# A change to a kernel

A Trainium2 kernel in raw Bass. Each change is traced through the code before it is run; then its result is given, and at the end why.

## The inputs

From the reference program:

~~~python
D_MODEL = 2048
BATCH = 1
SEQ = 256
DEPTH = 1
DEC_BATCH = 1
DEC_SEQ = 64
PAST_LEN = 256
CHUNK = 64
Q_BLOCK = 128
ATT_HEADS = 8
ATT_HD = 64
ATT_WIDTH = ATT_HEADS * 2 * ATT_HD
ROPE_DIM = ATT_HD // 4
ROPE_THETA = 500000.0
SSM_WIDTH = D_MODEL - ATT_WIDTH
SSM_P = 16
SSM_GROUPS = SSM_WIDTH // SSM_P
SSM_N = 64
DT_MIN = 0.001
DT_MAX = 0.1
IN_WIDTH = 3 * ATT_WIDTH + SSM_WIDTH
PEER_HEADS = 8
PEER_KEYS = 128
PEER_EXPERTS = PEER_KEYS * PEER_KEYS
PEER_QDIM = 256
PEER_HALF = PEER_QDIM // 2
PEER_TOPK = 16
PEER_BLOCK = 128
EPS = 1e-6
NEG_INF = -1e30
kernel_name = 'hymba_diffattn_s5_peer_stream_step'
~~~

The reference program's inputs, by name, type and shape:

~~~text
x_prompt: float32 [1, 256, 2048]
x_sample: float32 [1, 64, 2048]
cache_k: float32 [1, 1, 256, 8, 2, 64]
cache_v: float32 [1, 1, 256, 8, 128]
state_ssm_re: float32 [1, 1, 64, 64]
state_ssm_im: float32 [1, 1, 64, 64]
norm1_g: float32 [1, 2048]
w_in: float32 [1, 2048, 4096]
q_norm_g: float32 [1, 64]
k_norm_g: float32 [1, 64]
lambda_q1: float32 [1, 64]
lambda_k1: float32 [1, 64]
lambda_q2: float32 [1, 64]
lambda_k2: float32 [1, 64]
subln_g: float32 [1, 128]
ssm_a_re: float32 [1, 64, 64]
ssm_a_im: float32 [1, 64, 64]
ssm_log_dt: float32 [1, 64]
ssm_b_re: float32 [1, 64, 64, 16]
ssm_b_im: float32 [1, 64, 64, 16]
ssm_c_re: float32 [1, 64, 16, 64]
ssm_c_im: float32 [1, 64, 16, 64]
ssm_d: float32 [1, 1024]
w_glu: float32 [1, 1024, 1024]
b_glu: float32 [1, 1024]
w_out: float32 [1, 2048, 2048]
norm2_g: float32 [1, 2048]
w_peer_q: float32 [1, 2048, 2048]
peer_keys: float32 [1, 8, 2, 128, 128]
peer_u: float32 [1, 16384, 2048]
peer_v: float32 [1, 16384, 2048]
~~~

## The kernel

This version passes the check below. Parts that the changes do not touch are left out, as marked.

~~~python
import math
import numpy as np
import concourse.bass as bass
from concourse import mybir
from contextlib import ExitStack
F32 = mybir.dt.float32
F32R = mybir.dt.float32r
BF16 = mybir.dt.bfloat16
U32 = mybir.dt.uint32
I32 = mybir.dt.int32
ALU = mybir.AluOpType
ACT = mybir.ActivationFunctionType
AX = mybir.AxisListType
P = 128
D = 2048
T_PROMPT, T_SAMPLE = 256, 64
T = T_PROMPT + T_SAMPLE
TILES = [(0, 128), (128, 128), (256, 64)]
NT = len(TILES)
DC = D // P
COLS = 512
BLOCK = 2048
HEADS, HD = 8, 64
PAST = 256
SSM_W, SSM_P, GROUPS, SSM_N = 1024, 16, 64, 64
GP = GROUPS // 2
STEP = 8
CH_PROMPT, CH_SAMPLE = T_PROMPT // STEP, T_SAMPLE // STEP
CH = CH_PROMPT + CH_SAMPLE
PH, PK, TOPK = 8, 128, 16
HC = 2 * PH
EPS = 1e-6
LAM_INIT = 0.8 - 0.6 * math.exp(-0.3 * 0)
SLOTS = 4
SECTIONS = 4
SEC = PK // SECTIONS
TOK = T // SEC
LOW = -3.0e38
TWO_PI = (6.28125, 0.0019350051879882812, 3.0199159819e-07)
N_IN, N_GLU, N_OUT, N_PQ = 32, 4, 16, 16
B_IN, B_GLU = 0, N_IN
B_OUT = B_GLU + N_GLU
B_PQ = B_OUT + N_OUT
B_EXP = B_PQ + N_PQ
U_BLK, V_BLK = range(2)
def build(nc, io):
    ctx = ExitStack()
    def sb(name, shape, dt=F32):
        return ctx.enter_context(nc.sbuf_tensor(name, shape, dt))
    def sem(name):
        return ctx.enter_context(nc.semaphore(name))
    with ctx:
        ARENA = 43590
        ring = sb("ring", [P, SLOTS, BLOCK])
        ident = sb("ident", [P, P])
        iota = sb("iota", [P, PK])[:, :]
        with ExitStack() as front:
            arena = front.enter_context(nc.sbuf_tensor("arena", [P, ARENA], F32))
            small = front.enter_context(nc.sbuf_tensor("small", [P, 960], F32))
        with ExitStack() as front:
            xT = front.enter_context(nc.sbuf_tensor("xT", [P, DC, T], F32))[:, :, :]
        with ExitStack() as front:
            front.enter_context(nc.sbuf_tensor("arena_before_xn2T", [P, 12288], F32))
            xn2T = front.enter_context(nc.sbuf_tensor("xn2T", [P, DC, T], F32))[:, :, :]
            front.enter_context(nc.sbuf_tensor("arena_before_gates", [P, 23184 - 17408], F32))
            gates_T = front.enter_context(nc.sbuf_tensor("gates_T", [P, 2, T], F32))
        experts = sb("experts", [P, 28960])
        x_parts = sb("x_parts", [P, 2, DC, T], F32R)
        w_parts = sb("w_parts", [P, 4, 2, 512], F32R)
        h_parts = sb("h_parts", [P, 2, 2, T], F32R)
        psum = ctx.enter_context(nc.psum_tensor("psum", [P, 8, COLS], F32))
        used = [0]
        def stat(*dims):
            n = math.prod(dims)
            used[0] += n
            assert used[0] <= 960, used
            r = small[:, used[0] - n:used[0]]
            return r.rearrange("p (a b) -> p a b", a=dims[0]) if len(dims) == 2 else r
        def at(word, *dims):
            n = math.prod(dims)
            assert word + n <= ARENA, (word, dims)
            r = arena[:, word:word + n]
            if len(dims) == 2:
                return r.rearrange("p (a b) -> p a b", a=dims[0])
            if len(dims) == 3:
                return r.rearrange("p (a b c) -> p a b c", a=dims[0], b=dims[1])
            return r
        def spread(ap, *shape):
            return ap.broadcast_to(list(shape))
        g1, g2 = stat(DC), stat(DC)
# ... lines 91 to 104 left out
        WX = [at(17408, GP, 128), at(21504, GP, 128)]
        tmp_big = at(0, GP, 128)
        bbar = [at(4096, 512), at(4608, 512)]
        PWR, PWI = at(14336, 9, GP), at(14624, 9, GP)
# ... lines 109 to 113 left out
        AJR, AJI = at(28160, 8, GP), at(28416, 8, GP)
        CA = [at(29696, GP, 128), at(25600, GP, 128)]
# ... lines 116 to 128 left out
        X = at(0, STEP * 1024)
# ... lines 130 to 132 left out
        UG = at(8192, GROUPS, CH)
        FS = at(14336, CH, 2 * GP)
        WTs = at(42016, 2, 512)
        HP = at(0, CH + 2, 2 * GP)
        t1, t2 = at(16896, 2, 64), at(17024, 2, 64)
        HCt = at(2688, 2 * GP, CH)
        Y = at(17408, STEP * 1024)
# ... lines 140 to 149 left out
        eq_k = at(18432, PH * TOPK, TOPK)
        base = 24576
        sv, sif = at(base, NT * HC, TOPK), at(base + 768, NT * HC, TOPK)
        si = at(base + 1536, 4 * TOPK).bitcast(U32).rearrange("p (a b) -> p a b", a=4)
        fv = at(base + 1600, PH, TOPK)
        fp = at(base + 1728, 128).bitcast(U32).rearrange("p (a b) -> p a b", a=PH)
        pa_u, pb_u = at(base + 1856, 128).bitcast(U32), at(base + 1984, 128).bitcast(U32)
        pa, pb = at(base + 2112, PH, TOPK), at(base + 2240, PH, TOPK)
        gs = at(base + 2368, PH)
        gate, pick_i, pick_j = at(base + 2376, NT, 128), at(base + 2760, NT, 128), at(base + 3144, NT, 128)
        gT, grest = gates_T[:, 0, :], gates_T[:, 1, :]
        def ex(word, n, dt=F32):
            r = experts[:, word:word + n]
            return r if dt == F32 else r.bitcast(dt)
        H = ex(0, SEC * T).rearrange("p (i t) -> p i t", i=SEC)
        GM = ex(10240, SEC * T).rearrange("p (i t) -> p i t", i=SEC)
        acc = ex(20480, DC * T).rearrange("p (a b) -> p a b", a=DC)
        oneB = [ex(25600 + 640 * i, 640, BF16).rearrange("p (a b) -> p a b", a=TOK) for i in range(2)]
        oneA = [ex(26880 + 480 * i, 480, BF16).rearrange("p (a b) -> p a b", a=3) for i in range(2)]
        eqA = [ex(27840 + 160 * i, 160, BF16).rearrange("p (a b) -> p a b", a=TOK) for i in range(2)]
        iT, jT = ex(28160, 160, BF16), ex(28320, 160, BF16)
        gpart = ex(28480, 480, BF16).rearrange("p (a b) -> p a b", a=3)
        x3 = ex(0, NT * D).rearrange("p (a b) -> p a b", a=NT)
        def a_block(s):
            return B_EXP + 2 * SEC * s
        def b_block(s, half):
            return a_block(s) + SEC + half * SEC // 2
        def bank(b, n=COLS):
            return psum[:, b, 0:n]
        names = """consts x0 x1 x2 ssq var std rst xn tr1 xT x1_hi x1_lo mask ca c2
            slot0 slot1 slot2 slot3 in_mm in_out u_saved s5in
            lam_e lam s5dt s5exp s5sin s5w k7mm k7out k7st tz v_out k_out
            hvar hstd qk_ready qk_tr qkT  xg cache s_mm s_sm s_mx s_exp w_ready w_tr wT wT_part pv o_out
            ovar ostd o_ready x_in xs ug_tr ug wt_tr wt f_mm f_out hp hc h_out y_mm y_gl y_save y_in
            yT_tr y_hi y_lo glu_mm glu_b glu_s s_ready mix_tr mix_hi mix_lo x_re out_mm out_x bg
            ssq2 var2 std2 xn2 tr2 xn2T keys x_hi pq_mm qT sc_mm sc_out gmx gex picks pick_tr pickT
            x_lo w_hi w_lo w_used one eq gs_mm gs_out h_g e_w g_lo g_hi e_o e_acc x_sv x_bk fin_tr fin y_out dve act pool rec""".split()
        S = {n: sem(n) for n in names}
        class Chain:
            def __init__(self, eng, name):
                self.eng, self.sem, self.n = eng, S[name], 0
            def add(self, ins):
                self.n += 1
                ins.then_inc(self.sem, 1)
            def wait(self):
                self.eng.wait_ge(self.sem, self.n)
            def __call__(self, ins):
                self.add(ins)
                self.wait()
        block = ctx.enter_context(nc.Block())
        CONSTS = [(ident[:, :], io["ident"]), (g1, io["norm1_g"]), (g2, io["norm2_g"]),
# ... lines 201 to 207 left out
        ALL_CONSTS = 16 * len(CONSTS)
        @block.sync
        def _(sp):
            for n, (t0, r) in enumerate(TILES):
                sp.dma_start(x_tok[0:r, n, :], io["x"][t0:t0 + r, :]).then_inc(S[f"x{n}"], 16)
            def turn(source, first, base, i, free=True):
                for s in range(SLOTS):
                    src = io[source][bass.ds(i * SLOTS + (first + s), 1)].rearrange("o p n -> (o p) n")
                    if free:
                        sp.wait_ge(S["w_lo"], i * (4 * SLOTS) + 4 * (base + s - SLOTS + 1))
                    sp.dma_start(ring[:, s, :], src).then_inc(S[f"slot{s}"], 16)
            turn("w_in", 0, B_IN, 0, free=False)
# ... lines 220 to 264 left out
        def _(pool):
            for dst, src in S5IN:
                pool.dma_start(dst, src).then_inc(S["s5in"], 16)
            def low_parts(first, end):
                with pool.Fori(first // SLOTS, end // SLOTS) as i:
                    for k in range(SLOTS):
                        for q in range(4):
                            pool.wait_ge(S["w_hi"], i * (4 * SLOTS) + (4 * k + q + 1))
                            pool.tensor_tensor(w_parts[:, q, 1, :], ring[:, k, 512 * q:512 * (q + 1)], w_parts[:, q, 0, :].bitcast(F32),
                                               ALU.subtract).then_inc(S["w_lo"], 1)
# ... lines 275 to 279 left out
            def cols(ap):
                return ap.rearrange("p g (j n) -> p g j n", j=STEP)
            def steps(ap):
                return spread(ap.rearrange("p j g -> p g j").unsqueeze(3), *four)
            def chans(ap):
                return spread(ap.rearrange("p (g n) -> p g n", g=GP).unsqueeze(2), *four)
# ... lines 286 to 327 left out
        def _(act):
            chain = Chain(act, "act")
            for dst, src in CONSTS:
                act.dma_start(dst, src).then_inc(S["consts"], 16)
            for n, (t0, r) in enumerate(TILES):
                act.wait_ge(S[f"x{n}"], 16)
# ... lines 334 to 338 left out
            def high_rows(src, ready, hi_s):
                for m in range(12):
                    n, j = divmod(m, 4)
                    t0, r = TILES[n]
                    act.wait_ge(S[ready], m + 1)
                    act.activation(x_parts[:, 0, 4 * j:4 * j + 4, t0:t0 + r], src[:, 4 * j:4 * j + 4, t0:t0 + r],
                                   ACT.Copy).then_inc(S[hi_s], 1)
            def high(i, b, turn=SLOTS):
                k = b % SLOTS
                act.wait_ge(S[f"slot{k}"], i * (16 * turn // SLOTS) + 16 * (b // SLOTS + 1))
                for q in range(4):
                    if not (isinstance(i, int) and i == b == 0):
                        act.wait_ge(S["w_used"], i * (4 * turn) + (4 * b + q - 3))
                    act.activation(w_parts[:, q, 0, :], ring[:, k, 512 * q:512 * (q + 1)], ACT.Copy).then_inc(S["w_hi"], 1)
            high_rows(xT, "xT", "x1_hi")
            high(0, B_IN)
# ... lines 355 to 363 left out
            def evac_in(i, c2):
                for n, (t0, r) in enumerate(TILES):
                    dst = proj[0:r, bass.ds(i, 1), n, c2 * COLS:(c2 + 1) * COLS].rearrange("p o n -> p (o n)")
                    act.wait_ge(S["in_mm"], i * (2 * NT) + (c2 * NT + n + 1))
                    act.activation(dst, psum[0:r, 3 * c2 + n, :], ACT.Copy).then_inc(S["in_out"], 1)
            for b in range(1, 8):
                high(0, b)
# ... lines 371 to 391 left out
            for n, (t0, r) in enumerate(TILES):
                for j in range(4):
                    act.wait_ge(S["qk_tr"], 4 * n + j + 1)
                    act.activation(qkT[:, 4 * j:4 * j + 4, t0:t0 + r],
                                   bank((4 * n + j) % 8).rearrange("p (a b) -> p a b", a=4)[:, :, 0:r], ACT.Copy).then_inc(S["qkT"], 1)
            keys_of = [128, 256, 320]
            def weights_T(u):
                n, h = divmod(u, HEADS)
                r, kk = TILES[n][1], keys_of[n]
                act.wait_ge(S["w_tr"], u + 1)
                if u >= 2:
                    act.wait_ge(S["pv"], u - 1)
                full = kk // P
                src = bank(4 + u % 2).rearrange("p (a b) -> p a b", a=4)
                act.activation(wT[:, u % 2, 0:full, 0:r], src[:, 0:full, 0:r], ACT.Copy).then_inc(S["wT"], 1)
                if kk % P:
                    act.activation(wT[0:64, u % 2, full, 0:r], src[0:64, full, 0:r], ACT.Copy).then_inc(S["wT_part"], 1)
            for u in range(NT * HEADS):
                n, h = divmod(u, HEADS)
# ... lines 411 to 419 left out
            for k in range(8):
                act.wait_ge(S["ug_tr"], k + 1)
                act.activation(UG[:, 8 * k:8 * k + 8, :], bank(k, 320).rearrange("p (a b) -> p a b", a=8), ACT.Copy).then_inc(S["ug"], 1)
            for q in range(16):
                act.wait_ge(S["wt_tr"], q + 1)
                if q >= 2:
                    act.wait_ge(S["f_mm"], q - 1)
                act.activation(WTs[:, q % 2, :], bank(6 + q % 2), ACT.Copy).then_inc(S["wt"], 1)
                if q in (2, 5, 8):
                    n, r = q // 3, TILES[q // 3][1]
                    act.wait_ge(S["ovar"], n + 1)
                    act.activation(hv[0:r, 0:HEADS], hv[0:r, 0:HEADS], ACT.Sqrt).then_inc(S["ostd"], 1)
            for b in range(2):
                act.wait_ge(S["k7mm"], b + 1)
                act.activation(k7.rearrange("p (g c n) -> p c g n", c=2, n=SSM_P)[:, b],
                               bank(6 + b).rearrange("p (g n) -> p g n", g=GP), ACT.Copy).then_inc(S["k7out"], 1)
            for q in range(16):
                act.wait_ge(S["y_mm"], q + 1)
# ... lines 438 to 443 left out
            for n, (t0, r) in enumerate(TILES):
                for j in range(2):
                    act.wait_ge(S["yT_tr"], 2 * n + j + 1)
                    act.activation(x_parts[:, 0, 4 * j:4 * j + 4, t0:t0 + r],
                                   bank(2 * n + j).rearrange("p (a b) -> p a b", a=4)[:, :, 0:r], ACT.Copy).then_inc(S["y_hi"], 1)
            for b in range(1, N_GLU):
                high(0, B_GLU + b)
# ... lines 451 to 456 left out
            for n, (t0, r) in enumerate(TILES):
                for j in range(4):
                    act.wait_ge(S["mix_tr"], 4 * n + j + 1)
                    act.activation(x_parts[:, 0, 4 * j:4 * j + 4, t0:t0 + r],
                                   bank((4 * n + j) % 8).rearrange("p (a b) -> p a b", a=4)[:, :, 0:r], ACT.Copy).then_inc(S["mix_hi"], 1)
            for b in range(1, SLOTS):
                high(0, B_OUT + b)
# ... lines 464 to 475 left out
            def queries_out(c):
                act.wait_ge(S["w_used"], 4 * B_PQ + 16 * (c + 1))
                for k in range(4):
                    act.activation(qT[:, 4 * c + k, :], bank(4 * (c % 2) + k, T), ACT.Copy).then_inc(S["qT"], 1)
            def scores_out(c):
                for n, (t0, r) in enumerate(TILES):
                    act.wait_ge(S["sc_mm"], NT * c + n + 1)
                    act.activation(sc[0:r, n, COLS * c:COLS * (c + 1)], psum[0:r, 4 * (c % 2) + n, :], ACT.Copy).then_inc(S["sc_out"], 1)
            for b in range(N_PQ):
                if b:
                    high(0, B_PQ + b)
                if b and b % 4 == 0:
                    queries_out(b // 4 - 1)
                if b > 4 and b % 4 == 1:
                    scores_out(b // 4 - 1)
            high(0, a_block(0))
            queries_out(3)
            def gelu(s, i, k):
                act.wait_ge(S["w_used"], i * 16 + 4 * (a_block(s) + k + 1))
                act.activation(H[:, bass.ds(i * 4 + k, 1), :].rearrange("p o t -> p (o t)"), bank(k % 2, T),
                               ACT.Gelu_apprx_tanh).then_inc(S["h_g"], 1)
            def gates_out(s, i, k):
                dst = GM[:, :, bass.ds(i * (4 * TOK) + k * TOK, TOK)].rearrange("p i t -> p t i")
                act.wait_ge(S["gs_mm"], i * 4 + (SEC * s + k + 1))
                act.activation(dst, bank(2 + k % 2, TOK * SEC).rearrange("p (t i) -> p t i", t=TOK), ACT.Copy).then_inc(S["gs_out"], 1)
            def gates_out_two(i, k):
                dst = GM[:, :, bass.ds(i * (8 * TOK) + k * TOK, TOK)].rearrange("p i t -> p t i")
                act.wait_ge(S["gs_mm"], i * 8 + (k + 1))
                act.activation(dst, bank(2 + k % 2, TOK * SEC).rearrange("p (t i) -> p t i", t=TOK), ACT.Copy).then_inc(S["gs_out"], 1)
            act.wait_ge(S["x_sv"], 16 * NT)
            turns = SEC // SLOTS
            for s in range(SECTIONS):
                a, b0 = a_block(s), b_block(s, 0)
                if s:
                    act.wait_ge(S["e_w"], SEC * s)
                    act.wait_ge(S["g_lo"], 2 * SEC * s)
                def after(i, k):
                    gelu(s, i, k)
                    if s:
                        gates_out(s, i, k)
                for k in range(1, SLOTS):
                    high(0, a + k)
                    after(0, k - 1)
                    if s == 0 and k == 1:
                        scores_out(3)
                with act.Fori(1, turns // 2 if s == 0 else turns) as i:
                    for k in range(SLOTS):
                        high(i, a + k)
                        after(i + (-1 if k == 0 else 0), (k - 1) % SLOTS)
                if s == 0:
                    high(0, a + SEC // 2)
                    after(turns // 2 - 1, SLOTS - 1)
                    for n, (t0, r) in enumerate(TILES):
                        act.wait_ge(S["gmx"], n + 1)
                        act.activation(gate[0:r, n, :], gate[0:r, n, :], ACT.Exp).then_inc(S["gex"], 1)
                    def after_two(i, k):
                        gelu(0, i, SEC // 2 + k)
                        for e in range(2):
                            gates_out_two(i, 2 * k + e)
                    for k in range(1, SLOTS):
                        high(0, a + SEC // 2 + k)
                        after_two(0, k - 1)
                    with act.Fori(1, turns // 2) as i:
                        for k in range(SLOTS):
                            high(i, a + SEC // 2 + k)
                            after_two(i + (-1 if k == 0 else 0), (k - 1) % SLOTS)
                    high(0, b0)
                    after_two(turns // 2 - 1, SLOTS - 1)
                else:
                    high(0, b0)
                    after(turns - 1, SLOTS - 1)
                for k in range(1, SLOTS):
                    high(0, b0 + k)
                with act.Fori(1, turns) as i:
                    for k in range(SLOTS):
                        high(i, b0 + k)
                if s + 1 < SECTIONS:
                    high(0, a_block(s + 1))
        @block.vector
        def _(dve):
            chain = Chain(dve, "dve")
            def tt(out, a, b, op):
                return dve.tensor_tensor(out, a, b, op)
            def var_of(dst, src, n):
                return dve.tensor_scalar(dst, src, 1.0 / n, EPS, ALU.mult, ALU.add)
            def norm_rows(src, dst, ssq_s, var_s, std_s, xn_s):
                for n, (t0, r) in enumerate(TILES):
                    dve.wait_ge(S[ssq_s], n + 1)
                    var_of(var[0:r, n:n + 1], ssq[0:r, n:n + 1], D).then_inc(S[var_s], 1)
                for n, (t0, r) in enumerate(TILES):
                    dve.wait_ge(S[std_s], n + 1)
                    chain(dve.reciprocal(rstd[0:r, n:n + 1], var[0:r, n:n + 1]))
                    dve.tensor_scalar(dst[0:r, n, :], src[0:r, n, :], rstd[0:r, n:n + 1], None, ALU.mult).then_inc(S[xn_s], 1)
            def gain_out(dst, gain, tr_s, out_s):
                for n, (t0, r) in enumerate(TILES):
                    for j in range(4):
                        dve.wait_ge(S[tr_s], 4 * n + j + 1)
                        tt(dst[:, 4 * j:4 * j + 4, t0:t0 + r],
                           bank((4 * n + j) % 8).rearrange("p (a b) -> p a b", a=4)[:, :, 0:r],
                           spread(gain[:, 4 * j:4 * j + 4].unsqueeze(2), P, 4, r), ALU.mult).then_inc(S[out_s], 1)
            norm_rows(x_tok, x_tok, "ssq", "var", "std", "xn")
            dve.wait_ge(S["consts"], ALL_CONSTS)
            gain_out(xT, g1, "tr1", "xT")
            def low_rows(src_of, hi_s, lo_s, quads=4):
                for m in range(quads * NT):
                    n, j = divmod(m, quads)
                    t0, r = TILES[n]
                    dve.wait_ge(S[hi_s], m + 1)
                    part = (slice(None), slice(4 * j, 4 * j + 4), slice(t0, t0 + r))
                    tt(x_parts[:, 1][part], src_of(m, r, part), x_parts[:, 0][part].bitcast(F32), ALU.subtract).then_inc(S[lo_s], 1)
            def from_bank(m, r, part):
                return bank(m % 8).rearrange("p (a b) -> p a b", a=4)[:, :, 0:r]
            low_rows(lambda m, r, part: xT[part], "x1_hi", "x1_lo")
            chain(tt(lam_in[:, 0:2, :], lam_in[:, 0:2, :], lam_in[:, 2:4, :], ALU.mult))
            dve.tensor_reduce(lam2, lam_in[:, 0:2, :], AX.X, ALU.add).then_inc(S["lam_e"], 1)
            dve.wait_ge(S["lam"], 1)
            chain(tt(nlam, lam2[:, 1:2], lam2[:, 0:1], ALU.subtract))
# ... lines 593 to 627 left out
            def times(outr, outi, ar, ai, br, bi, tmp):
                chain(tt(outr, ar, br, ALU.mult))
                chain(tt(tmp, ai, bi, ALU.mult))
                chain(tt(outr, outr, tmp, ALU.subtract))
                chain(tt(outi, ar, bi, ALU.mult))
                chain(tt(tmp, ai, br, ALU.mult))
                chain(tt(outi, outi, tmp, ALU.add))
# ... lines 635 to 642 left out
            def per_channel(ap):
                return spread(ap.unsqueeze(2), P, GP, SSM_P)
            def grp(ap):
                return ap.rearrange("p (g n) -> p g n", g=GP)
# ... lines 647 to 649 left out
            def cols(ap):
                return ap.rearrange("p g (j n) -> p g j n", j=STEP)
            def steps(ap):
                return spread(ap.rearrange("p j g -> p g j").unsqueeze(3), *four)
            def chans(ap):
                return spread(grp(ap).unsqueeze(2), *four)
# ... lines 656 to 674 left out
                def per_head(ap):
                    return spread(ap[0:r, :].rearrange("p (k h) -> p k h", k=2).unsqueeze(3), *heads)
# ... lines 677 to 694 left out
            def head_out(u):
                n, h = divmod(u, HEADS)
                r = TILES[n][1]
                dve.wait_ge(S["pv"], u + 1)
                dve.tensor_copy(o_tok[0:r, n, 128 * h:128 * h + 128], psum[0:r, 6 + u % 2, 0:128]).then_inc(S["o_out"], 1)
            dve.wait_ge(S["mask"], 16)
            dve.wait_ge(S["k_out"], 16 * NT)
            units = NT * HEADS
            for u in range(units + 3):
                scores, weights = u < units, 1 <= u <= units
                if scores:
# ... lines 706 to 711 left out
                    if n < 2:
                        tt(dst, src, spread(mask[0:r, n:n + 1, 0:kk], r, 2, kk), ALU.add).then_inc(S["s_sm"], 1)
                    else:
                        dve.tensor_copy(dst, src).then_inc(S["s_sm"], 1)
                if u >= 3:
                    head_out(u - 3)
# ... lines 718 to 742 left out
            for n, (t0, r) in enumerate(TILES):
# ... lines 744 to 751 left out
                chain(tt(o, o, spread(hr[0:r, 0:HEADS].unsqueeze(2), r, HEADS, 2 * HD), ALU.mult))
                tt(o, o, spread(sub_g[0:r].unsqueeze(1), r, HEADS, 2 * HD), ALU.mult).then_inc(S["o_ready"], 1)
            dve.wait_ge(S["f_mm"], 16)
            for ri in range(2):
# ... lines 756 to 762 left out
            def chunk(i, old, new, add, k):
                a8rs, u1, u2 = spread(a8r.unsqueeze(1), P, k, 64), t1[:, 0:k, :], t2[:, 0:k, :]
                tt(u1, old, a8rs, ALU.mult).then_inc(S["rec"], 1)
                tt(u2[:, :, 0:GP], old[:, :, GP:], spread(a8n[:, 0:GP].unsqueeze(1), P, k, GP), ALU.mult).then_inc(S["rec"], 1)
                tt(u2[:, :, GP:], old[:, :, 0:GP], spread(a8n[:, GP:].unsqueeze(1), P, k, GP), ALU.mult).then_inc(S["rec"], 1)
                dve.wait_ge(S["rec"], i * 5 + 3)
                tt(u1, u1, u2, ALU.add).then_inc(S["rec"], 1)
                dve.wait_ge(S["rec"], i * 5 + 4)
                tt(new, u1, add, ALU.add).then_inc(S["rec"], 1)
                dve.wait_ge(S["rec"], i * 5 + 5)
# ... lines 773 to 783 left out
            for c in range(2):
                for n, (t0, r) in enumerate(TILES):
                    dve.wait_ge(S["glu_mm"], 3 * c + n + 1)
                    cc = slice(c * COLS, (c + 1) * COLS)
                    tt(z_tok[0:r, n, cc], psum[0:r, 3 * c + n, :], bglu[0:r, cc], ALU.add).then_inc(S["glu_b"], 1)
            dve.wait_ge(S["y_in"], 16 * NT)
            dve.wait_ge(S["glu_s"], 2 * NT)
# ... lines 791 to 794 left out
            for c in range(4):
                for n, (t0, r) in enumerate(TILES):
                    dve.wait_ge(S["out_mm"], 3 * c + n + 1)
                    xx = x2[0:r, n, c * COLS:(c + 1) * COLS]
                    tt(xx, psum[0:r, 3 * (c % 2) + n, :], xx, ALU.add).then_inc(S["out_x"], 1)
            norm_rows(x2, xn2, "ssq2", "var2", "std2", "xn2")
            gain_out(xn2T, g2, "tr2", "xn2T")
# ... lines 802 to 823 left out
            for n, (t0, r) in enumerate(TILES):
# ... lines 825 to 829 left out
                top16(r, lambda k: cand[0:r, k, :], lambda k: fv[0:r, k, :], lambda k: fp[0:r, k, :],
                      lambda k: cand2[0:r, k, :], PH)
                tt(gate[0:r, n, :].rearrange("p (h k) -> p h k", h=PH), fv[0:r], spread(fv[0:r, :, 0:1], r, PH, TOPK),
                   ALU.subtract).then_inc(S["gmx"], 1)
                fpu = fp[0:r].rearrange("p h k -> p (h k)")
                chain(dve.tensor_scalar(pa_u[0:r], fpu, 4, None, ALU.logical_shift_right))
                chain(dve.tensor_scalar(pb_u[0:r], fpu, 15, None, ALU.bitwise_and))
                for c, (pu, pf, pick) in enumerate(((pa_u, pa, pick_i), (pb_u, pb, pick_j))):
                    flat = pf[0:r].rearrange("p h k -> p (h k)")
                    chain(dve.tensor_copy(flat, pu[0:r]))
                    chain(tt(eq_k[0:r], spread(iota[0:r, 0:TOPK].unsqueeze(1), r, PH * TOPK, TOPK),
                             spread(flat.unsqueeze(2), r, PH * TOPK, TOPK), ALU.is_equal))
                    e4 = eq_k[0:r].rearrange("p (h k) a -> p h k a", h=PH)
                    chain(tt(e4, e4, spread(f4[:, :, c, :].unsqueeze(2), *four), ALU.mult))
                    chain(dve.tensor_reduce(pick[0:r, n, :], eq_k[0:r], AX.X, ALU.add))
            for n, (t0, r) in enumerate(TILES):
                dve.wait_ge(S["gex"], n + 1)
                g3 = gate[0:r, n, :].rearrange("p (h k) -> p h k", h=PH)
                chain(dve.tensor_reduce(gs[0:r], g3, AX.X, ALU.add))
                chain(dve.reciprocal(gs[0:r], gs[0:r]))
                tt(g3, g3, spread(gs[0:r].unsqueeze(2), r, PH, TOPK), ALU.mult).then_inc(S["picks"], 1)
                dve.wait_ge(S["picks"], n + 1)
            for n, (t0, r) in enumerate(TILES):
                dve.wait_ge(S["pick_tr"], n + 1)
                for k, dst in enumerate((gT, iT, jT)):
                    chain(dve.tensor_copy(dst[:, t0:t0 + r], psum[:, 4 + n, 128 * k:128 * k + r]))
            chain(dve.tensor_copy(gpart[:, 0, :], gT))
            chain(tt(grest, gT, gpart[:, 0, :], ALU.subtract))
            chain(dve.tensor_copy(gpart[:, 1, :], grest))
            chain(tt(grest, grest, gpart[:, 1, :], ALU.subtract))
            chain(dve.tensor_copy(gpart[:, 2, :], grest))
            def one_hots(s, i, k, free=True):
                tok = bass.ds(i * (4 * TOK) + k * TOK, TOK)
                base = SEC * s + k
                if free:
                    dve.wait_ge(S["gs_mm"], i * 4 + (base - 1))
                keys_i = iota[:, SEC * s:SEC * (s + 1)]
                tt(eqA[k % 2], spread(keys_i.unsqueeze(1), P, TOK, SEC), spread(iT[:, tok].unsqueeze(2), P, TOK, SEC),
                   ALU.is_equal).then_inc(S["eq"], 1)
                tt(oneB[k % 2], spread(iota.unsqueeze(1), P, TOK, PK), spread(jT[:, tok].unsqueeze(2), P, TOK, PK),
                   ALU.is_equal).then_inc(S["one"], 1)
                dve.wait_ge(S["eq"], i * 4 + (base + 1))
                tt(oneA[k % 2].rearrange("p c (t i) -> p c t i", t=TOK), spread(eqA[k % 2].unsqueeze(1), P, 3, TOK, SEC),
                   spread(gpart[:, :, tok].unsqueeze(3), P, 3, TOK, SEC), ALU.mult).then_inc(S["one"], 1)
            def parts(s, half, i, k, free=True):
                h = H[:, bass.ds(i * 8 + k, 1), :].rearrange("p o t -> p (o t)")
                hi, lo = h_parts[:, k % 2, 0, :], h_parts[:, k % 2, 1, :]
                done = SEC * (2 * s + half) + k + 1
                if half == 0:
                    g = GM[:, bass.ds(i * 8 + k, 1), :].rearrange("p o t -> p (o t)")
                    tt(h, h, g, ALU.mult).then_inc(S["e_w"], 1)
                    dve.wait_ge(S["e_w"], i * 8 + (SEC * s + k + 1))
                if free:
                    dve.wait_ge(S["w_used"], i * 16 + (4 * b_block(s, half) + 2 * (k - 1)))
                dve.tensor_scalar(hi, h, 1.0, None, ALU.mult).then_inc(S["g_hi"], 1)
                dve.wait_ge(S["g_hi"], i * 8 + done)
                tt(lo, h, hi.bitcast(F32), ALU.subtract).then_inc(S["g_lo"], 1)
            for s in range(SECTIONS):
                for k in range(4):
                    one_hots(s, 0, k, s or k >= 2)
                with dve.Fori(1, SEC // 4) as i:
                    for k in range(4):
                        one_hots(s, i, k)
                dve.wait_ge(S["gs_out"], SEC * (s + 1))
                dve.wait_ge(S["h_g"], SEC * (s + 1))
                for k in range(8):
                    parts(s, 0, 0, k, k >= 2)
                with dve.Fori(1, SEC // 8) as i:
                    for k in range(8):
                        parts(s, 0, i, k)
                for half in range(2):
                    if half == 0:
                        parts(s, 1, 0, 0)
                    for k in range(8):
                        if k % 4 == 3:
                            dve.wait_ge(S["w_used"], 4 * b_block(s, half) + 2 * SEC - 1 + k // 4)
                        else:
                            dve.wait_ge(S["e_o"], 6 * (2 * s + half) + k - k // 4 + 1)
                        a = acc[:, 8 * half + k, :]
                        if s == 0:
                            dve.tensor_copy(a, bank(k, T)).then_inc(S["e_acc"], 1)
                        else:
                            tt(a, bank(k, T), a, ALU.add).then_inc(S["e_acc"], 1)
                    if half == 0:
                        for k in range(1, 8):
# ... lines 915 to 919 left out
            for n, (t0, r) in enumerate(TILES):
                for j in range(4):
                    dve.wait_ge(S["fin_tr"], 4 * n + j + 1)
                    xx = x3[0:r, n, COLS * j:COLS * (j + 1)]
                    tt(xx, psum[0:r, (4 * n + j) % 8, :], xx, ALU.add).then_inc(S["fin"], 1)
        @block.tensor
        def _(pe):
            def transposes(src_of, ready, tr, out, quads, extra=0):
                for n, (t0, r) in enumerate(TILES):
                    pe.wait_ge(S[ready], n + 1)
                    for j in range(quads):
                        m = quads * n + j
                        if m >= 8:
                            pe.wait_ge(S[out], m - 7)
                        for k in range(4):
                            ins = pe.transpose(psum[:, m % 8, 128 * k:128 * k + r], src_of(n, r, 4 * j + k), ident[0:r, 0:r])
                        ins.then_inc(S[tr], 1)
            def dense(i, g0, per_chunk, chunks, mm, out, first=False):
                for c in range(chunks):
                    for dc in range(4 * per_chunk):
# ... lines 940 to 982 left out
            def key_blocks(n):
                return [min(P, keys_of[n] - a) for a in range(0, keys_of[n], P)]
            def weights_T(u):
                n, r, b = u // HEADS, TILES[u // HEADS][1], u % 2
                pe.wait_ge(S["w_ready"], u + 1)
                if u >= 2:
                    pe.wait_ge(S["wT"], u - 1)
                if u >= 2 * HEADS + 2:
                    pe.wait_ge(S["wT_part"], u - 2 * HEADS - 1)
                for k, w in enumerate(key_blocks(n)):
                    ins = pe.transpose(psum[0:w, 4 + b, 128 * k:128 * k + r], sm[0:r, b, 0, 128 * k:128 * k + w], ident[0:r, 0:r])
                ins.then_inc(S["w_tr"], 1)
# ... lines 995 to 1026 left out
            def state_matrices(q):
                if q >= 2:
                    pe.wait_ge(S["wt"], q - 1)
                for k in range(4):
                    ins = pe.transpose(psum[:, 6 + q % 2, 128 * k:128 * k + 128], WX[k % 2][:, 2 * q + k // 2, :], ident[:, :])
                ins.then_inc(S["wt_tr"], 1)
            def state_inputs(q):
                pe.wait_ge(S["wt"], q + 1)
                for k in range(8):
                    gp, ri, par = 2 * q + k // 4, (k // 2) % 2, k % 2
                    ins = pe.matmul(psum[64 * par:64 * par + 64, 3 * ri + gp // 12, CH * (gp % 12):CH * (gp % 12) + CH],
                                    WTs[:, q % 2, 128 * (2 * (k // 4) + ri) + 64 * par:128 * (2 * (k // 4) + ri) + 64 * par + 64],
                                    UG[:, 2 * gp + par, :], start=True, stop=True)
                ins.then_inc(S["f_mm"], 1)
# ... lines 1041 to 1088 left out
            def product(out, q, column, moving, start, stop):
                c = slice(column, column + 128)
                pe.matmul(out, w_parts[:, q, 0, c], moving(0), start=start, stop=False)
                pe.matmul(out, w_parts[:, q, 0, c], moving(1), start=False, stop=False)
                return pe.matmul(out, w_parts[:, q, 1, c], moving(0), start=False, stop=stop)
            def key_scores(c):
                pe.wait_ge(S["qT"], 4 * (c + 1))
                for n, (t0, r) in enumerate(TILES):
                    for j in range(4):
                        hc = 4 * c + j
                        ins = pe.matmul(psum[0:r, 4 * (c % 2) + n, 128 * j:128 * j + 128], qT[:, hc, t0:t0 + r],
                                        keys[:, 128 * hc:128 * (hc + 1)], start=True, stop=True)
                    ins.then_inc(S["sc_mm"], 1)
            pe.wait_ge(S["keys"], 16)
            for c in range(4):
                for b in range(4):
                    if c and b == 1:
                        key_scores(c - 1)
                    for q in range(4):
                        pe.wait_ge(S["w_lo"], 4 * B_PQ + 16 * c + 4 * b + q + 1)
                        for k in range(4):
                            if c >= 2 and b == q == k == 0:
                                pe.wait_ge(S["sc_out"], NT * (c - 1))
                            ins = product(psum[:, 4 * (c % 2) + k, 0:T], q, 128 * k, lambda p: x_parts[:, p, 4 * b + q, :],
                                          b == q == 0, b == q == 3)
                        ins.then_inc(S["w_used"], 1)
            pe.wait_ge(S["sc_out"], 3 * NT)
            def spread_gates(i, step, g, free=True):
                pe.wait_ge(S["one"], i * (2 * step) + 2 * (g + 1))
                if free:
                    pe.wait_ge(S["gs_out"], i * step + (g - 1))
                for t in range(TOK):
                    for c in range(3):
                        ins = pe.matmul(psum[:, 2 + g % 2, SEC * t:SEC * (t + 1)], oneB[g % 2][:, t, :],
                                        oneA[g % 2][:, c, SEC * t:SEC * (t + 1)], start=c == 0, stop=c == 2)
                ins.then_inc(S["gs_mm"], 1)
            for s in range(SECTIONS):
                def block_in(i, b, free=True):
                    if free:
                        pe.wait_ge(S["h_g"], i * 4 + (SEC * s + b - 1))
                    for q in range(4):
                        pe.wait_ge(S["w_lo"], i * 16 + (4 * (a_block(s) + b) + q + 1))
                        for d in range(4):
                            dc = 4 * q + d
                            ins = product(bank(b % 2, T), q, 128 * d, lambda p: x_parts[:, p, dc, :], dc == 0, dc == DC - 1)
                        ins.then_inc(S["w_used"], 1)
                if s == 0:
                    for b in range(SLOTS):
                        block_in(0, b, b >= 2)
                        if b == 0:
                            key_scores(3)
                    with pe.Fori(1, SEC // SLOTS // 2) as i:
                        for b in range(SLOTS):
                            block_in(i, b)
                    for n, (t0, r) in enumerate(TILES):
                        pe.wait_ge(S["picks"], n + 1)
                        for k, src in enumerate((gate, pick_i, pick_j)):
                            ins = pe.transpose(psum[:, 4 + n, 128 * k:128 * k + r], src[0:r, n, :], ident[0:r, 0:r])
                        ins.then_inc(S["pick_tr"], 1)
                    for b in range(SLOTS):
                        block_in(0, SEC // 2 + b)
                        for g in (2 * b, 2 * b + 1):
                            spread_gates(0, 8, g, g >= 2)
                    with pe.Fori(1, SEC // SLOTS // 2) as i:
                        for b in range(SLOTS):
                            block_in(i, SEC // 2 + b)
                            for g in (2 * b, 2 * b + 1):
                                spread_gates(i, 8, g)
                else:
                    pe.wait_ge(S["e_acc"], 16 * s - 4)
                    with pe.Fori(0, SEC // SLOTS) as i:
                        for b in range(SLOTS):
                            block_in(i, b)
                            spread_gates(i, 4, SEC * s + b)
                pe.wait_ge(S["gs_out"], SEC * (s + 1))
                for half in range(2):
                    def experts_out(i, first=False, last=False):
                        for k in range(SLOTS):
                            for q in range(4):
                                ii = q // 2
                                if q % 2 == 0:
                                    pe.wait_ge(S["g_lo"], i * 8 + (SEC * (2 * s + half) + 2 * k + ii + 1))
                                pe.wait_ge(S["w_lo"], i * 16 + (4 * (b_block(s, half) + k) + q + 1))
                                start, stop = first and k == ii == 0, last and k == 3 and ii == 1
                                for d in range(4):
                                    dd = 4 * (q % 2) + d
                                    if start and (s or half):
                                        pe.wait_ge(S["e_acc"], 8 * (2 * s + half - 1) + dd + 1)
                                    ins = product(bank(dd, T), q, 128 * d, lambda p: h_parts[:, ii, p, :], start, stop)
                                    if stop and d < 3:
                                        ins.then_inc(S["e_o"], 1)
                                ins.then_inc(S["w_used"], 1)
# ... lines 1181 to 1184 left out
            for n, (t0, r) in enumerate(TILES):
                for j in range(4):
                    m = 4 * n + j
                    if m == 0:
                        pe.wait_ge(S["e_acc"], 16 * SECTIONS)
                    if m >= 8:
                        pe.wait_ge(S["fin"], m - 7)
# ... lines 1192 to 1194 left out
def stream(w, order=None):
    rows, columns = w.shape
    b = w.reshape(rows // COLS, 4, P, columns // COLS, COLS).transpose(3, 0, 2, 1, 4)
    if order is not None:
        b = b[order]
    return np.ascontiguousarray(b.reshape(-1, P, BLOCK))
def states(a):
    a = a.reshape(GP, 2, SSM_N, *a.shape[2:])
    return np.ascontiguousarray(np.moveaxis(a, 0, 2).reshape(P, GP, *a.shape[3:]).reshape(P, -1))
def kernel(**inputs):
# ... lines 1205 to 1212 left out
    for n, (t0, r) in enumerate(TILES):
# ... lines 1214 to 1246 left out
    io = {k: nc.dram_tensor(f"in_{k}", v.shape, F32, kind="ExternalInput").ap() for k, v in arrays.items()}
    outs = {"y": (T, D), "k_all": (T, 1024), "v_all": (T, 1024), "states": (P, 2, 2 * GP)}
    for k, shape in outs.items():
        io[k] = nc.dram_tensor(f"out_{k}", shape, F32, kind="ExternalOutput").ap()
    for k, n in (("u_tmp", 1024), ("y_tmp", 1024), ("x_tmp", D)):
        io[k] = nc.dram_tensor(k, (T, n), F32, kind="Internal").ap()
# ... lines 1253 to 1260 left out
~~~

## The check

Each version is built for the chip and then run in the instruction-level simulator with its race detector on. The run must end, and the outputs must be finite and agree with the reference within bounds. A version can fail by a data race, a semaphore race, a deadlock, NaN or inf, wrong values, a read of memory that it has not written, or a refusal by the build. The simulator fills memory that was never written with NaN and refuses most reads of bytes that still belong to an earlier tile.

## Change 1, to the kernel above

~~~diff
--- before.py
+++ after.py
@@ -64,7 +64,7 @@
             xn2T = front.enter_context(nc.sbuf_tensor("xn2T", [P, DC, T], F32))[:, :, :]
             front.enter_context(nc.sbuf_tensor("arena_before_gates", [P, 23184 - 17408], F32))
             gates_T = front.enter_context(nc.sbuf_tensor("gates_T", [P, 2, T], F32))
-        experts = sb("experts", [P, 28960])
+        experts = sb("experts", [P, 29120])
         x_parts = sb("x_parts", [P, 2, DC, T], F32R)
         w_parts = sb("w_parts", [P, 4, 2, 512], F32R)
         h_parts = sb("h_parts", [P, 2, 2, T], F32R)
@@ -166,9 +166,10 @@
         acc = ex(20480, DC * T).rearrange("p (a b) -> p a b", a=DC)
         oneB = [ex(25600 + 640 * i, 640, BF16).rearrange("p (a b) -> p a b", a=TOK) for i in range(2)]
         oneA = [ex(26880 + 480 * i, 480, BF16).rearrange("p (a b) -> p a b", a=3) for i in range(2)]
-        eqA = [ex(27840 + 160 * i, 160, BF16).rearrange("p (a b) -> p a b", a=TOK) for i in range(2)]
-        iT, jT = ex(28160, 160, BF16), ex(28320, 160, BF16)
-        gpart = ex(28480, 480, BF16).rearrange("p (a b) -> p a b", a=3)
+        eqA = ex(27840, 160, BF16).rearrange("p (a b) -> p a b", a=TOK)
+        iT, jT = ex(28000, 160, BF16), ex(28160, 160, BF16)
+        gpart = ex(28320, 480, BF16).rearrange("p (a b) -> p a b", a=3)
+        gsum = ex(28800, TOK * SEC)
         x3 = ex(0, NT * D).rearrange("p (a b) -> p a b", a=NT)
         def a_block(s):
             return B_EXP + 2 * SEC * s
@@ -494,14 +495,6 @@
                 act.wait_ge(S["w_used"], i * 16 + 4 * (a_block(s) + k + 1))
                 act.activation(H[:, bass.ds(i * 4 + k, 1), :].rearrange("p o t -> p (o t)"), bank(k % 2, T),
                                ACT.Gelu_apprx_tanh).then_inc(S["h_g"], 1)
-            def gates_out(s, i, k):
-                dst = GM[:, :, bass.ds(i * (4 * TOK) + k * TOK, TOK)].rearrange("p i t -> p t i")
-                act.wait_ge(S["gs_mm"], i * 4 + (SEC * s + k + 1))
-                act.activation(dst, bank(2 + k % 2, TOK * SEC).rearrange("p (t i) -> p t i", t=TOK), ACT.Copy).then_inc(S["gs_out"], 1)
-            def gates_out_two(i, k):
-                dst = GM[:, :, bass.ds(i * (8 * TOK) + k * TOK, TOK)].rearrange("p i t -> p t i")
-                act.wait_ge(S["gs_mm"], i * 8 + (k + 1))
-                act.activation(dst, bank(2 + k % 2, TOK * SEC).rearrange("p (t i) -> p t i", t=TOK), ACT.Copy).then_inc(S["gs_out"], 1)
             act.wait_ge(S["x_sv"], 16 * NT)
             turns = SEC // SLOTS
             for s in range(SECTIONS):
@@ -509,41 +502,31 @@
                 if s:
                     act.wait_ge(S["e_w"], SEC * s)
                     act.wait_ge(S["g_lo"], 2 * SEC * s)
-                def after(i, k):
-                    gelu(s, i, k)
-                    if s:
-                        gates_out(s, i, k)
-                for k in range(1, SLOTS):
-                    high(0, a + k)
-                    after(0, k - 1)
-                    if s == 0 and k == 1:
-                        scores_out(3)
-                with act.Fori(1, turns // 2 if s == 0 else turns) as i:
-                    for k in range(SLOTS):
-                        high(i, a + k)
-                        after(i + (-1 if k == 0 else 0), (k - 1) % SLOTS)
+                def gelus(i, first, first_k=0):
+                    for k in range(first_k, SLOTS):
+                        high(i, a + first + k)
+                        gelu(s, i + (-1 if k == 0 else 0), first + (k - 1) % SLOTS)
+                high(0, a + 1)
+                gelu(s, 0, 0)
                 if s == 0:
+                    scores_out(3)
+                gelus(0, 0, 2)
+                if s == 0:
+                    with act.Fori(1, turns // 2) as i:
+                        gelus(i, 0)
                     high(0, a + SEC // 2)
-                    after(turns // 2 - 1, SLOTS - 1)
+                    gelu(0, 0, SEC // 2 - 1)
                     for n, (t0, r) in enumerate(TILES):
                         act.wait_ge(S["gmx"], n + 1)
                         act.activation(gate[0:r, n, :], gate[0:r, n, :], ACT.Exp).then_inc(S["gex"], 1)
-                    def after_two(i, k):
-                        gelu(0, i, SEC // 2 + k)
-                        for e in range(2):
-                            gates_out_two(i, 2 * k + e)
-                    for k in range(1, SLOTS):
-                        high(0, a + SEC // 2 + k)
-                        after_two(0, k - 1)
-                    with act.Fori(1, turns // 2) as i:
-                        for k in range(SLOTS):
-                            high(i, a + SEC // 2 + k)
-                            after_two(i + (-1 if k == 0 else 0), (k - 1) % SLOTS)
-                    high(0, b0)
-                    after_two(turns // 2 - 1, SLOTS - 1)
+                    gelus(0, SEC // 2, 1)
+                    with act.Fori(1 + turns // 2, turns) as i:
+                        gelus(i, 0)
                 else:
-                    high(0, b0)
-                    after(turns - 1, SLOTS - 1)
+                    with act.Fori(1, turns) as i:
+                        gelus(i, 0)
+                high(0, b0)
+                gelu(s, turns - 1, SLOTS - 1)
                 for k in range(1, SLOTS):
                     high(0, b0 + k)
                 with act.Fori(1, turns) as i:
@@ -849,8 +832,8 @@
                 chain(dve.reciprocal(gs[0:r], gs[0:r]))
                 tt(g3, g3, spread(gs[0:r].unsqueeze(2), r, PH, TOPK), ALU.mult).then_inc(S["picks"], 1)
                 dve.wait_ge(S["picks"], n + 1)
-            for n, (t0, r) in enumerate(TILES):
-                dve.wait_ge(S["pick_tr"], n + 1)
+            dve.wait_ge(S["pick_tr"], NT)
+            for n, (t0, r) in enumerate(TILES):
                 for k, dst in enumerate((gT, iT, jT)):
                     chain(dve.tensor_copy(dst[:, t0:t0 + r], psum[:, 4 + n, 128 * k:128 * k + r]))
             chain(dve.tensor_copy(gpart[:, 0, :], gT))
@@ -863,14 +846,25 @@
                 base = SEC * s + k
                 if free:
                     dve.wait_ge(S["gs_mm"], i * 4 + (base - 1))
+                if not (isinstance(i, int) and i == base == 0):
+                    dve.wait_ge(S["one"], i * 8 + 2 * base)
                 keys_i = iota[:, SEC * s:SEC * (s + 1)]
-                tt(eqA[k % 2], spread(keys_i.unsqueeze(1), P, TOK, SEC), spread(iT[:, tok].unsqueeze(2), P, TOK, SEC),
+                tt(eqA, spread(keys_i.unsqueeze(1), P, TOK, SEC), spread(iT[:, tok].unsqueeze(2), P, TOK, SEC),
                    ALU.is_equal).then_inc(S["eq"], 1)
                 tt(oneB[k % 2], spread(iota.unsqueeze(1), P, TOK, PK), spread(jT[:, tok].unsqueeze(2), P, TOK, PK),
                    ALU.is_equal).then_inc(S["one"], 1)
                 dve.wait_ge(S["eq"], i * 4 + (base + 1))
-                tt(oneA[k % 2].rearrange("p c (t i) -> p c t i", t=TOK), spread(eqA[k % 2].unsqueeze(1), P, 3, TOK, SEC),
+                tt(oneA[k % 2].rearrange("p c (t i) -> p c t i", t=TOK), spread(eqA.unsqueeze(1), P, 3, TOK, SEC),
                    spread(gpart[:, :, tok].unsqueeze(3), P, 3, TOK, SEC), ALU.mult).then_inc(S["one"], 1)
+            def gates_out(s, i, k):
+                three = psum[:, 2 + 2 * (k % 2):4 + 2 * (k % 2), 0:TOK // 2 * 3 * SEC].rearrange("p b (t c i) -> p b t i c", t=TOK // 2, c=3)
+                dst = GM[:, :, bass.ds(i * (4 * TOK) + k * TOK, TOK)].rearrange("p i (b t) -> p b t i", b=2)
+                dve.wait_ge(S["gs_mm"], i * 4 + (SEC * s + k + 1))
+                dve.tensor_reduce(dst, three, AX.X, ALU.add).then_inc(S["gs_out"], 1)
+            def group(s, i, k, first=False):
+                one_hots(s, i, k, not (first and s == 0 and k < 2))
+                if not (first and k == 0):
+                    gates_out(s, i + (-1 if k == 0 else 0), (k - 1) % 4)
             def parts(s, half, i, k, free=True):
                 h = H[:, bass.ds(i * 8 + k, 1), :].rearrange("p o t -> p (o t)")
                 hi, lo = h_parts[:, k % 2, 0, :], h_parts[:, k % 2, 1, :]
@@ -886,10 +880,11 @@
                 tt(lo, h, hi.bitcast(F32), ALU.subtract).then_inc(S["g_lo"], 1)
             for s in range(SECTIONS):
                 for k in range(4):
-                    one_hots(s, 0, k, s or k >= 2)
+                    group(s, 0, k, first=True)
                 with dve.Fori(1, SEC // 4) as i:
                     for k in range(4):
-                        one_hots(s, i, k)
+                        group(s, i, k)
+                gates_out(s, SEC // 4 - 1, 3)
                 dve.wait_ge(S["gs_out"], SEC * (s + 1))
                 dve.wait_ge(S["h_g"], SEC * (s + 1))
                 for k in range(8):
@@ -1118,9 +1113,9 @@
                 if free:
                     pe.wait_ge(S["gs_out"], i * step + (g - 1))
                 for t in range(TOK):
-                    for c in range(3):
-                        ins = pe.matmul(psum[:, 2 + g % 2, SEC * t:SEC * (t + 1)], oneB[g % 2][:, t, :],
-                                        oneA[g % 2][:, c, SEC * t:SEC * (t + 1)], start=c == 0, stop=c == 2)
+                    b, n = divmod(t, TOK // 2)
+                    ins = pe.matmul(psum[:, 2 + 2 * (g % 2) + b, 3 * SEC * n:3 * SEC * (n + 1)], oneB[g % 2][:, t, :],
+                                    oneA[g % 2][:, :, SEC * t:SEC * (t + 1)], start=True, stop=True)
                 ins.then_inc(S["gs_mm"], 1)
             for s in range(SECTIONS):
                 def block_in(i, b, free=True):
@@ -1155,7 +1150,7 @@
                             for g in (2 * b, 2 * b + 1):
                                 spread_gates(i, 8, g)
                 else:
-                    pe.wait_ge(S["e_acc"], 16 * s - 4)
+                    pe.wait_ge(S["e_acc"], 16 * s - 2)
                     with pe.Fori(0, SEC // SLOTS) as i:
                         for b in range(SLOTS):
                             block_in(i, b)
~~~

### Trace

1. The diff, hunk by hunk.
- `experts` grows from 28960 to 29120 words, so `x_parts`, `w_parts` and `h_parts` after it move up 160 words.
- `eqA` becomes one buffer at 27840. `iT`, `jT`, `gpart` move to 28000, 28160, 28320, and `gsum` is named at 28800.
- ACT loses `gates_out` and `gates_out_two`; its gelu loops are rewritten as `gelus`.
- DVE waits `pick_tr` for `NT` once, before all copies.
- `one_hots` gains a wait on `one`. New DVE `gates_out` reduces PSUM into `GM` and increments `gs_out`; `group` interleaves the two.
- The DVE section loop calls `group` and a final `gates_out`.
- PE `spread_gates` writes 96 columns per token into bank pairs 2,3 or 4,5.
- The PE section wait becomes `16 * s - 2`.

2. Space. After the `front` stacks close, `experts` starts where `arena` started. Words: 29120 + 10240 + 4096 + 1280 = 44736. With `ring` 8192, `ident` 128 and `iota` 128 the peak is 53184 words, or 212736 bytes. The Trainium skill gives about 208 KiB usable, 212992 bytes. It fits with at most 256 bytes left; any reserve held by the builder is not printed.

3. The shift over the arena. `x_parts` now covers arena words 29120..39360, `w_parts` 39360..43456, `h_parts` 43456..44736. Is a live arena tensor newly covered? `WTs` at 42016..43040 lay in `w_parts` at offset 2816..3840 and now at 2656..3680: q=2 low, q=3 high and q=3 low both times. `CA[0]` at 29696..33792 lies wholly in `x_parts` both times. New cover such as 43296..43456 by `w_parts`, or 36640..36800 by the y-phase low parts, may hold tensors whose `at` lines are left out. That remains a risk without a printed fault.

4. New small buffers. `iT` takes words 28000..28160. `pick_j` is `at(base + 3144, NT, 128)`, words 27720..28104, so `iT` covers part of tile 2's `pick_j` (27976..28104). Could the tile 0 copy into `iT` overwrite it before PE transposes it? `dve.wait_ge(S["pick_tr"], NT)` now precedes every copy, and tile 2's increment sits on its last transpose, of `pick_j`. MATMULs complete in program order by the Trainium skill's TensorE page, so all nine reads are over. `eqA` (27840..28000) and `oneA` (from 26880, over `gate`) are written later still. `gpart` ends at 28800; `gsum` is neither written nor read.

5. ACT gelu order, `SEC` = 32, `turns` = 8. At s=0: `high(0, a + 1)`, gelu 0, `scores_out(3)`, then `gelus(0, 0, 2)` gives gelus 1 and 2. The loop i=1..3 starts with `gelu(s, i - 1, 3)` = 3 and ends at 14. Next come block 16, `gelu(0, 0, 15)`, the exponentials, and gelus 16, 17, 18. Loop i=5..7 starts with high of block 20 and gelu 4·4+3 = 19, ending at 30; `high(0, b0)` and gelu 31 close. Each index occurs once. For i=5 the slot wait adds 80, five turns, which is right. For s>0 the same sequence runs over i=1..7. Bank parity is `k % 2` and 15 gives bank 1, agreeing with `block_in`.

6. The DVE gate loop. `TOK` = 10, 32 groups per section. At s=0: one-hots 0; one-hots 1 then gates 0; one-hots 2 (waits `gs_mm` ≥ 1) then gates 1 (≥ 2). At i=4, k=0: one-hots 16 waits `gs_mm` ≥ 15, then `gates_out(s, 3, 3)` waits 3·4+4 = 16. The last is `gates_out(s, 7, 3)`, waiting 32. PE group g waits `one` ≥ 2(g+1) and `gs_out` ≥ g−1. DVE has already issued gates 0..g−2 when it waits for PE's group g−1, so no cycle forms. At s=1, group 32 waits `gs_mm` ≥ 31, already reached.

7. Single `eqA`: can the next `is_equal` overwrite it while the product still reads it? `dve.wait_ge(S["one"], i * 8 + 2 * base)` needs both increments of every earlier group; group 1 waits 2, group 16 waits 32. Two increments per group, four groups per trip: 8. The read after write is closed by the `eq` wait. `oneB` and `oneA` reuse needs `gs_mm` ≥ g−1, which covers group g−2. One engine increments each of these semaphores.

8. PSUM layout. Token t goes to bank `2 + 2 * (g % 2) + t // 5`, columns 96n..96n+96, ending at 480, within a bank. Moving data is `[P, 3, 32]`, 96 elements in c,i order; the output is a flat 96. The counts agree. `start=True` clears written bits over the whole bank, but every matmul has disjoint columns and none accumulates, so data stay. The three parts are then summed by DVE in fp32.

9. The reduction's operands. `three` has free dims b=2 (step 512), t=5 (96), i=32 (1), c=3 (32): four free dims, within the 4-D layout of the Trainium skill's SBUF page. Its Advanced Details page allows one instruction to read several PSUM banks. The output is fp32 `GM` in SBUF with b, t, i dims, shape `[P, 2, 5, 32]`, and reduction over X removes c.

10. Bank conflicts. While DVE reads pair 2,3, PE writes pair 4,5 and banks 0,1; ACT reads 0,1. Group g+2 returns to a pair only with `gs_out` ≥ g+1. Banks 4..6 first hold picks, but `one` from group 0 follows the chained copies. `scores_out(3)` read banks 4..6 before the picks existed. For s>0, banks 0..5 must be emptied of the previous half 1: 16(s−1)+8+6 = 16s−2, the new wait. At s=1 that is 14. Banks 6 and 7 are protected by the per-`dd` `e_acc` wait.

11. Waits that left with the ACT blocks. ACT's `GM` writes came after its `x_sv`, `e_w` and `g_lo` waits. DVE's first `GM` write waits `gs_mm`; PE's group 0 follows `block_in(0, 16)`, which waits `h_g` ≥ 15, given after ACT passed `x_sv`. Prior `GM` readers are DVE's own `parts`, each followed by its `e_w` wait. DVE waits `gs_out` ≥ 32(s+1) before reading `GM`; PE's same wait precedes `experts_out` into banks 2..5.

12. Weighing. No printed line yields a race, deadlock or wrong index. The riskiest new access is the `iT` write over tile 2's `pick_j`, closed by `dve.wait_ge(S["pick_tr"], NT)`. What remains open is the 160-word shift over unseen arena tensors, which would appear as a race or as a refused read, and then the margin of at most 256 bytes. The forecast is a pass.

Verdict before the run: it passes the check (chance of passing: 72 in 100).

### Result

The version passed the check.

## Why change 1 passed

A near version failed with a data race:

~~~text
RaceCondition: Single-core race (core 0)
WRITE(experts) without proper synchronization with prior op READ(arena) which is PE instruction #4417, but this WRITE is only synchronized with PE instructions through #4411.
Prior Instruction I-11821 :  PE Matmult out=[dt.float32@psum_set+3328:[[4096, 128], [1, 64]]] in=[dt.float32@ident_set:[[128, 64], [1, 64]], dt.float32@arena_set+27976:[[43590, 64], [1, 128]]] start_tensor_calc=True stop_tensor_calc=True is_transpose=True tile_size=(64, 128) tile_position=(0, 0)  update:S[pick_tr]++1
[cut]
~~~

From that version to this one:

~~~diff
--- before.py
+++ after.py
@@ -833,6 +833,6 @@
                 tt(g3, g3, spread(gs[0:r].unsqueeze(2), r, PH, TOPK), ALU.mult).then_inc(S["picks"], 1)
                 dve.wait_ge(S["picks"], n + 1)
-            for n, (t0, r) in enumerate(TILES):
-                dve.wait_ge(S["pick_tr"], n + 1)
+            dve.wait_ge(S["pick_tr"], NT)
+            for n, (t0, r) in enumerate(TILES):
                 for k, dst in enumerate((gT, iT, jT)):
                     chain(dve.tensor_copy(dst[:, t0:t0 + r], psum[:, 4 + n, 128 * k:128 * k + r]))
~~~

The change moves `iT` to words 28000 to 28160 of `experts`. `pick_j` spans 27720 to 28104 of `arena`, and its tile 2 is 27976 to 28104. The tile 0 copy into `iT` writes 128 bf16 values, words 28000 to 28064, inside that tile. DVE must therefore not copy before PE has transposed tile 2's `pick_j`.

`dve.wait_ge(S["pick_tr"], NT)` ahead of the copy loop keeps this right. The tile's increment sits on its last transpose, of `pick_j`, and the TensorE page of the Trainium skill states that MATMULs complete in program order.

The near version waited `n + 1` inside the loop. Its message names a WRITE to `experts` against a READ of `arena` at 27976 on 64 partitions, with `update:S[pick_tr]++1`: tile 2's `pick_j`. Three transposes per tile make #4417 the ninth and #4411 the third, so DVE was ordered only behind tile 0. `iT` is the only copy target in the printed loop that overlaps those words: `jT` starts at 28160.

The old kernel's per-tile wait was safe because `iT` then began at 28160, past 28104. The deciding facts are the code's word ranges and the message's rule that a WRITE needs synchronization with a prior READ of the same bytes.

On a chip. No chip run of this version is shown, and a pass in the simulator leaves that open.

The trace in hindsight. Step 4 decided it: it computed the overlap of `iT` with tile 2's `pick_j`, asked whether the tile 0 copy could come too early, and closed it with the `NT` wait. The near run confirms exactly that hazard. Step 3 rested on left-out `at(...)` lines for the 160-word shift, and step 2 left any builder reserve open beside a margin of at most 256 bytes; the pass settles both for the simulator and build only.

To carry over. When a buffer is moved so that it lies over another tensor's bytes under a different name, compute the overlap per tile and check that the wait before the first write covers the last read of every tile it overlaps, not only the tile being copied.
